# Two-layer trunk with attention, convolution and pooling branches and gated feed-forward

A Trainium2 kernel in Tile, and a series of changes to it. Each change is traced through the code, then its result is given.

The kernel streams every weight in one fixed list, `ORDER`: `load_to` issues chained loads on the sync queue into `raw` and `rawt` tiles, `split_to` makes `hi` and `lo` pairs from them, and `take` walks the list and hands out the next pair. Items of kind `ada` are multiplied on the Tensor engine while `take` passes them; items of kind `adt` and `pre` are put on `due`, and `run_due` works them off on the Vector engine and elsewhere. Each of the two layers makes the convolution, attention and pooling branches, mixes them, adds the `wout` product to `xres`, normalises, runs the `up` and `down` feed-forward and normalises again. Small closures in `todo`, `bg`, `later` and `unfinished` put scaling and end steps between the large products. Slots of tagged pools and the recorded reads and writes of each tile order the engines.

## The inputs

The reference program's inputs, by name, type and shape:

~~~text
x: float32 [1, 256, 1024]
c: float32 [1, 1024]
ctx: float32 [1, 256, 1024]
c_ctx: float32 [1024]
w_ada: float32 [2, 1024, 6144]
b_ada: float32 [2, 6144]
w_in: float32 [2, 1024, 7680]
b_in: float32 [2, 7680]
q_gain: float32 [2, 128]
k_gain: float32 [2, 128]
conv_dw_w: float32 [2, 31, 1024]
conv_dw_b: float32 [2, 1024]
conv_ln_g: float32 [2, 1024]
conv_ln_b: float32 [2, 1024]
conv_pw_w: float32 [2, 1024, 1024]
conv_pw_b: float32 [2, 1024]
pool_w: float32 [2, 4, 256, 256]
pool_scale: float32 [2, 1024]
w_out: float32 [2, 1024, 1024]
b_out: float32 [2, 1024]
ln1_g: float32 [2, 1024]
ln1_b: float32 [2, 1024]
ln2_g: float32 [2, 1024]
ln2_b: float32 [2, 1024]
w_up: float32 [2, 1024, 5632]
ffn_dw_w: float32 [2, 3, 2816]
ffn_dw_b: float32 [2, 2816]
w_down: float32 [2, 2816, 1024]
~~~

## The kernel

This version passes the check below. Parts that the changes do not touch are left out, as marked.

~~~python
from contextlib import ExitStack
import concourse.bass as bass
import concourse.tile as tile
from concourse import mybir
from concourse._compat import with_exitstack
F32 = mybir.dt.float32
F32R = mybir.dt.float32r
AF = mybir.ActivationFunctionType
ALU = mybir.AluOpType
AX = mybir.AxisListType
P = 128
DEPTH = 2
D = 1024
KT = 8
SEQ = 256
NTOK = 512
NH = 8
HD = 128
DFF = 2816
FT = 22
KTAPS = 31
Q_END, K_END, V_END = 1024, 1280, 1536
CONV_END, POOL_END = 3584, 4608
ALPHA = float((2 * DEPTH) ** 0.25)
LN_EPS = 1e-5
RMS_EPS = 1e-6
WINDOWS = (2, 4, 8, 16)
CH = 1024
NW = 5
NRAW = 5
NRAWT = 3
LA = 8
LA0 = 14
NCP = 6
NWARM = 16
LS = 3
NSLOT = 55
HOLD = 3
NFF = 3
S3 = (1, 0)
PV3 = (0, 0)
QLATE = 2
FLUSH = (13, 14)
LATER = 1
HEAD_AT = (0, 1, 2, 4, 5, 7, 9, 10)
MIX_AT = 4
GRP = 3
GATES = ((0, 2), (0, 5), (1, 2), (1, 5))
TAPS_LATER = 60
NTAPS = ((10, 6, 10, 1000), (12, 7, 11, 1000))
_VEC = [
    ("b_in", 60), ("b_ada", 48), ("dw_b", 8), ("cln_g", 8), ("cln_b", 8), ("pw_b", 8),
    ("pscale", 8), ("b_out", 8), ("ln1_g", 8), ("ln1_b", 8), ("ln2_g", 8), ("ln2_b", 8),
    ("fdw_b", 22), ("fdw_w", 66), ("dw_w", 248),
]
VOFF = {}
_o = 0
for _n, _w in _VEC:
    VOFF[_n] = _o
    _o += _w
NV = _o
_ADA = {(0, "mix"): ((0, 2),), (0, "up"): ((0, 5),), (1, "conv"): ((1, 2),), (1, "up"): ((1, 5),)}
_ADT = {(0, "mix"): ((0, 4), (0, 3)), (0, "up"): ((1, 1),), (0, "down"): ((1, 0), (1, 4), (1, 3))}
PRE = [("conv", 1, j, h) for j in range(8) for h in range(2)] + [("kv", 1, k) for k in range(4)]
PRE += [("q", 1, c, k) for c in range(2) for k in range(4)]
def _spread(main, extra):
    res, n = [], 0
    for i, x in enumerate(main):
        res.append(x)
        while n < len(extra) and n * len(main) < (i + 1) * len(extra):
            res.append(extra[n])
            n += 1
    return res
def weight_order(l):
    o = [("conv", l, j, h) for j in range(8) for h in range(2)]
    o += [("kv", l, k2) for k2 in range(4)]
    o += [("q", l, c, k2) for c in range(2) for k2 in range(4)]
    for n in range(16):
        b, i = (("g0", "g2", "pool")[n % 3], n // 3) if n < 12 else ("g1", n - 12)
        o += [(b, l, 2 * i), (b, l, 2 * i + 1)]
        if n >= MIX_AT and (n - MIX_AT) % 3 == 0 and n - MIX_AT < 12:
            o.append(("plw", l, (n - MIX_AT) // 3))
    o += [("pw", l, c) for c in range(8)]
    ada = {
        ph: [("ada", a, m, k) for a, m in _ADA.get((l, ph), ()) for k in range(KT)] for ph in ("mix", "conv", "up")
    }
    adt = {ph: [("adt", a, m, c) for a, m in _ADT.get((l, ph), ()) for c in range(KT)] for ph in ("mix", "up", "down")}
    o = o[:GRP] + ada["conv"] + o[GRP:20] + _spread(o[20:], _spread(ada["mix"], adt["mix"]) if l == 0 else [])
    o += [("wout", 0, h, p) for h in range(2) for p in range(4)] if l == 0 else [("wout", 1, k) for k in range(KT)]
    up = [("up", l, j, h) for j in range(FT) for h in range(2)]
    o += up[:GRP] + ada["up"] + _spread(up[GRP:], _spread([("pre",) + it for it in PRE if l == 0], adt["up"]))
    if l == 0:
        down = [("down", 0, h, p) for h in range(2) for p in range(FT // 2)]
        o += _spread(down[:-HOLD - 2], adt["down"]) + down[-HOLD - 2:]
    else:
        o += [("down", 1, k) for k in range(FT)]
    return o
def full_order():
    first = [[("ad0", 0, q, k) for k in range(KT)] for q in range(4)]
    xs = [[("x", 0, 2 * q), ("x", 0, 2 * q + 1)] for q in range(4)]
    o = weight_order(0)
    conv = [x for x in o if x[0] == "conv"][:NCP]
    res = first[0] + xs[0] + conv[:2] + first[1][:4] + conv[2:3] + first[1][4:] + conv[3:4] + xs[1]
    res += first[2][:4] + conv[4:5] + first[2][4:] + conv[5:6] + xs[2] + xs[3] + first[3]
    return res + [x for x in o if x not in conv] + weight_order(1)
ORDER = full_order()
def width(it):
    if it[0] in ("x", "pre"):
        return 0
    if it[0] in ("plw", "ad0"):
        return 512
    return 1024
# ... lines 113 to 116 left out
NWST = _o
OFFSET.update((("pre",) + it, OFFSET[it]) for it in PRE)
@with_exitstack
def trunk(ctx: ExitStack, tc: tile.TileContext, xT, xn, cT, crow, wst, vec, brow, grow, rows, bgate, rope, icnt, ident, out):
    nc = tc.nc
    V, A, G, PE, SP = nc.vector, nc.scalar, nc.gpsimd, nc.tensor, nc.sync
    const = ctx.enter_context(tc.tile_pool(name="const", bufs=1))
    wp = ctx.enter_context(tc.tile_pool(name="wp", bufs=NW))
    sp = ctx.enter_context(tc.tile_pool(name="sp", bufs=1))
    st = ctx.enter_context(tc.tile_pool(name="st", bufs=4))
    dp = ctx.enter_context(tc.tile_pool(name="dp", bufs=1, space=bass.MemoryType.DRAM))
    pmm = ctx.enter_context(tc.tile_pool(name="pmm", bufs=4, space=bass.MemoryType.PSUM))
    pax = ctx.enter_context(tc.tile_pool(name="pax", bufs=3, space=bass.MemoryType.PSUM))
    pad = ctx.enter_context(tc.tile_pool(name="pad", bufs=1, space=bass.MemoryType.PSUM))
    cnt = [0]
    def uid(name):
        cnt[0] += 1
        return f"{name}{cnt[0]}"
    def S(dt=F32, name="s"):
        return sp.tile([P, 512], dt, tag="s", name=uid(name), bufs=NSLOT)
    halves = {}
    def ST(T, dt=F32, name="s"):
        if T > SEQ:
            return S(dt, name)
        if (name, dt) in halves:
            return halves.pop((name, dt))[:, SEQ:]
        t = S(dt, name)
        halves[name, dt] = t
        return t[:, :SEQ]
    strict = [True]
    def pin(ins):
        return tc.keep_in_program_order(ins) if strict else ins
    def mmb():
        return pmm.tile([P, 512], F32, tag="mm", name=uid("mm"))
    def aux():
        return pax.tile([P, 512], F32, tag="ax", name=uid("ax"))
    def sm(w, name, bufs=None):
        return st.tile([P, w], F32, tag=f"sm_{name}", name=uid(name), bufs=bufs)
    ID = const.tile([P, P], F32, name="ID")
    ct = const.tile([P, KT, 2], F32, name="ct")
    A.dma_start(ct, cT.rearrange("p (k s) -> p k s", s=2))
    A.dma_start(ID, ident)
    vt = [const.tile([P, NV], F32, name=f"vt{l}") for l in range(DEPTH)]
    A.dma_start(vt[0], vec[0])
    ic = const.tile([P, 4, 2, 8], F32, name="ic")
    mhalf = const.tile([P, 4], F32, name="mhalf")
    V.memset(mhalf, -0.5)
    def col(l, name, j, n=1):
        o = VOFF[name] + j
        return vt[l][:, o:o + n]
    loads = []
    def load(dst, src, behind=True):
        i = SP.dma_start(dst, src).ins
        if behind and loads:
            tc.add_manual_dep(
                i, loads[-1].name, mybir.DependencyInfo(mybir.DependencyClass.NoSync, mybir.DependencyReason.DATA),
                reason="order of loads",
            )
        loads.append(i)
# ... lines 176 to 182 left out
    def side(i):
        return sides[0] - LA <= i <= sides[-1]
    scr = {}
    ahead = [([j for j in others if j > i] + [len(ORDER) - 1] * LS)[LS - 1] for i in range(len(ORDER))]
    def load_to(i):
        while nxt["load"] <= min(i, len(ORDER) - 1):
# ... lines 189 to 205 left out
            if it[0] in ("adt", "pre") or (not side(nxt["load"]) and nxt["load"] % (NRAW + NRAWT) >= NRAW):
                t = wp.tile([P, CH], F32, tag="rawt", name=f"rawt{nxt['load']}", bufs=NRAWT)
            else:
                t = wp.tile([P, CH], F32, tag="raw", name=f"raw{nxt['load']}", bufs=NRAW)
# ... lines 210 to 212 left out
    def split_to(i):
        while nxt["split"] <= min(i, len(ORDER) - 1):
# ... lines 215 to 229 left out
            hi = wp.tile([P, CH], F32R, tag="hi", name=f"hi{n}")
            lo = wp.tile([P, CH], F32R, tag="lo", name=f"lo{n}")
# ... lines 232 to 237 left out
    def take(it):
        while True:
            i = nxt["use"]
            nxt["use"] += 1
            load_to(i + (LA0 if strict else LA))
            split_to(i if strict or only else ahead[i])
            if ORDER[i][0] not in ("ada", "adt", "pre") and unfinished:
                unfinished[0][0] -= 1
                if not unfinished[0][0]:
                    unfinished.pop(0)[1]()
            if ORDER[i] == it:
                return raw.pop(it) if it[0] == "ad0" else split.pop(it)
            if ORDER[i][0] == "ada":
                ada(*ORDER[i][1:])
            elif ORDER[i][0] in ("adt", "pre"):
                due.append(ORDER[i])
    def take_ada():
        while ORDER[nxt["use"]][0] in ("ada", "adt", "pre"):
            i = nxt["use"]
            nxt["use"] += 1
            load_to(i + LA)
            if ORDER[i][0] == "ada":
                ada(*ORDER[i][1:])
            else:
                due.append(ORDER[i])
        while unfinished:
            unfinished.pop(0)[1]()
    def split_on():
        only.clear()
        split_to(ahead[nxt["use"] - 1])
    sc = const.tile([P, KT, 32], F32, name="sc")
# ... lines 269 to 273 left out
    def row_tiles(src, name):
        res = []
        for h in range(2):
            res.append(S(name=name))
            load(res[h], src[:, h * 512:(h + 1) * 512].to_broadcast([P, 512]), False)
        return res
    def param_row(l, i):
        n = l * 5 + i
        return row_tiles(rows[n:n + 1, :], "prow")
    unfinished = []
    due = []
    def ada(l, m, k):
        w = raw.pop(("ada", l, m, k))
        if k == 0:
            ada_ps[l, m] = pad.tile([P, 256], F32, tag="ad", name=uid("ad"))
# ... lines 289 to 293 left out
        if k == KT - 1:
            del ada_ps[l, m]
            row = sm(256, "adarow", bufs=1)
            if (l, m) in GATES:
                V.tensor_tensor(row, ps, bias_of.pop((l, m))[:, :256], op=ALU.add)
                gate_row[l, m] = dp.tile([2, D], F32, name=uid("grow"))
# ... lines 300 to 307 left out
    cb = const.tile([P, 2, D], F32, name="cb")
    prod = const.tile([P, D], F32, name="prod")
    def adt(l, m, c):
        w = raw.pop(("adt", l, m, c))
        n = 2 if l == 0 or m < 2 else 1
        if c == 0:
            mods[l, m] = const.tile([P, KT, 2], F32, name=f"mod{l}_{m}")
            if n == 1:
                G.memset(mods[l, m], 0.0)
        for s in range(n):
            tc.keep_in_program_order(V.tensor_tensor_reduce(
                prod, w, cb[:, s], 1.0, col(l, "b_ada", m * 8 + c), ALU.mult, ALU.add, mods[l, m][:, c, s:s + 1],
            ))
    def run_due(n):
        for _ in range(min(n, len(due))):
            it = due.pop(0)
            (adt if it[0] == "adt" else pre)(*it[1:])
    def pre(*it):
        r = raw.pop(("pre",) + it)
        hi = wp.tile([P, CH], F32R, tag="hi", name=uid("prehi"))
# ... lines 328 to 330 left out
        scr[it] = dp.tile([P, CH], F32, name=uid("scr"))
        load(scr[it], r, False)
    def ada_end(l, m, row):
# ... lines 334 to 336 left out
        mt = const.tile([P, KT, 2], F32, name=f"mod{l}_{m}")
# ... lines 338 to 344 left out
    def bc2(c):
        return c.unsqueeze(2).to_broadcast([P, KT, 2])
# ... lines 347 to 352 left out
    def part(hl, a, b):
        if isinstance(hl[0], tuple):
            return tuple(x[a // 512][:, a % 512:a % 512 + b - a] for x in hl)
        return hl[0][:, a:b], hl[1][:, a:b]
    def lo_of(src, hi, T, name="l"):
        lo = ST(T, F32R, name + "lo")
        V.tensor_tensor(lo[:, :T], src[:, :T], hi[:, :T].bitcast(F32), op=ALU.subtract)
        return lo
    def hilo(src, T, name="x"):
        hi = ST(T, F32R, name + "hi")
        A.activation(hi[:, :T], src[:, :T], AF.Copy)
        return hi, lo_of(src, hi, T, name)
# ... lines 365 to 377 left out
    def v3(t, ns):
        return t[:, :ns * SEQ].rearrange("p (s t) -> p s t", s=ns)
    def half(s):
        return slice(s * SEQ, (s + 1) * SEQ)
    def mmB(w, src, T, ps=None, s=None):
        ps = mmb() if ps is None else ps
        a, b = (0, T) if s is None else (s * SEQ, (s + 1) * SEQ)
        mm3(ps[:, a:b], [(part(w, k * P, (k + 1) * P), part(src[k], a, b)) for k in range(len(src))])
        return ps
    def mm_by_k(its, src, ks, T, s=None):
        a, b = (0, T) if s is None else (s * SEQ, (s + 1) * SEQ)
        for k in ks:
            for w, ps in its:
                mm3(ps[:, a:b], [(part(w, k * P, (k + 1) * P), part(src[k], a, b))], first=(k == 0), last=(k == KT - 1))
    class Norm:
        def __init__(self):
            self.nat, self.stats = {}, {}
        def feed(self, i, s, pair):
# ... lines 396 to 403 left out
            for tt in range(2):
                if (s, tt) not in self.stats:
                    self.stats[s, tt] = st.tile([P, 4, 6], F32, tag="bst", name=uid("bst"), bufs=5)
                V.bn_stats(self.stats[s, tt][:, i, :], a[:, tt * 256:(tt + 1) * 256])
        def norm(self, s):
            mv = sm(4, "mv")
            for tt in range(2):
                V.bn_aggr(mv[:, 2 * tt:2 * tt + 2], self.stats[s, tt].rearrange("p a b -> p (a b)"))
            ve, rs = sm(2, "ve"), sm(2, "lrs")
            V.tensor_scalar(ve, mv.rearrange("p (t x) -> p t x", x=2)[:, :, 1], LN_EPS, None, op0=ALU.add)
            G.tensor_tensor(rs, ve, mhalf[:, :2], op=ALU.pow)
            nm = sm(2, "nm")
            V.scalar_tensor_tensor(
                nm, mv.rearrange("p (t x) -> p t x", x=2)[:, :, 0], -1.0, rs, op0=ALU.mult, op1=ALU.mult,
            )
            for i in range(4):
                n = self.nat[i, s]
                for tt in range(2):
                    if i % 2:
                        A.activation(
                            n[:, half(tt)], n[:, half(tt)], AF.Identity, scale=rs[:, tt:tt + 1], bias=nm[:, tt:tt + 1],
                        )
                    else:
                        V.tensor_scalar(
                            n[:, half(tt)], n[:, half(tt)], mv[:, 2 * tt:2 * tt + 1], rs[:, tt:tt + 1],
                            op0=ALU.subtract, op1=ALU.mult,
                        )
# ... lines 431 to 437 left out
    class Residual:
        def __init__(self, gates, res):
            self.gates, self.res, self.stats, self.mv = gates, res, {}, {}
        def evict(self, tt, h, ps):
# ... lines 442 to 444 left out
            if tt not in self.stats:
                self.stats[tt] = st.tile([P, 4, 6], F32, tag="bst", name=uid("bst"), bufs=5)
# ... lines 447 to 454 left out
        def norm(self, tt):
            mv, rs = self.moments(tt)
            nm = sm(1, "nm")
            V.scalar_tensor_tensor(nm, mv[:, 0:1], -1.0, rs, op0=ALU.mult, op1=ALU.mult)
            a, b = self.res[tt]
            V.tensor_scalar(a, a, mv[:, 0:1], rs, op0=ALU.subtract, op1=ALU.mult)
            A.activation(b, b, AF.Identity, scale=rs, bias=nm)
# ... lines 462 to 470 left out
        def modulated(self, s, sA, sB, hs, T):
            for i in range(4):
                a = self.back(i, s)
                for c2 in range(2):
                    c = 2 * i + c2
                    if c not in hs:
                        hs[c] = ST(T, F32R, "hh"), ST(T, F32R, "hl")
                    hh, hl = hs[c]
                    src = a[:, half(c2)]
                    A.activation(hh[:, half(s)], src, AF.Identity, scale=sA[:, c, s:s + 1], bias=sB[:, c, s:s + 1])
                    t = ST(SEQ, name="h32")
                    V.tensor_scalar(
                        t[:, :SEQ], src, sA[:, c, s:s + 1], sB[:, c, s:s + 1], op0=ALU.mult, op1=ALU.add,
                    )
                    V.tensor_tensor(hl[:, half(s)], t[:, :SEQ], hh[:, half(s)].bitcast(F32), op=ALU.subtract)
        def scaled(self, tts, g, b):
            def one(x, h):
                tc.keep_in_program_order(V.scalar_tensor_tensor(x, x, ALPHA, g[h], op0=ALU.mult, op1=ALU.mult))
                tc.keep_in_program_order(V.tensor_tensor(x, x, b[h], op=ALU.add))
            return [lambda x=self.res[tt][h], h=h: one(x, h) for tt in tts for h in range(2)]
    def affine(l, name, shift, scale, tag):
        sA = const.tile([P, KT, 2], F32, name=f"sA{tag}")
        sB = const.tile([P, KT, 2], F32, name=f"sB{tag}")
        V.tensor_scalar(sA, scale, 1.0, None, op0=ALU.add)
        V.tensor_tensor(sB, sA, bc2(col(l, name + "_b", 0, 8)), op=ALU.mult)
        V.tensor_tensor(sB, sB, shift, op=ALU.add)
        V.tensor_tensor(sA, sA, bc2(col(l, name + "_g", 0, 8)), op=ALU.mult)
        return sA, sB
    def gate_tiles(l, m):
        return [row_tiles(gate_row[l, m][s:s + 1, :], "gate") for s in range(1 if l else 2)]
    def token_products(l, kind, src, r, between, after):
        nk = len(src)
        def mm(ps, k, tt, w, o):
            mm3(ps, [(part(src[k], tt * P, (tt + 1) * P), part(w, o, o + 512))], first=(k == 0), last=(k == nk - 1))
        if l == 0:
            for h in range(2):
                pss = [mmb() for _ in range(4)]
                its = [(kind, 0, h, p) for p in range(nk // 2)]
                n = len(its) - (HOLD if h else 1)
                for p in range(n):
                    w = take(its[p])
                    for tt in range(4):
                        for x in range(2):
                            mm(pss[tt], 2 * p + x, tt, w, x * 512)
                    run_due(2)
                ws = [take(it) for it in its[n:]]
                for tt in range(4):
                    for p, w in zip(range(n, len(its)), ws):
                        for x in range(2):
                            mm(pss[tt], 2 * p + x, tt, w, x * 512)
                    r.evict(tt, h, pss[tt])
                    if h:
                        r.norm(tt)
                        if tt == 1:
                            between()
        else:
            pss = [[mmb() for _ in range(2)] for _ in range(2)]
            its = [(kind, 1, k) for k in range(nk)]
            n = nk - (HOLD if kind == "wout" else NW)
            for k in range(n):
                w = take(its[k])
                for tt in range(2):
                    for h in range(2):
                        mm(pss[tt][h], k, tt, w, h * 512)
            ws = [take(it) for it in its[n:]]
            for tt in range(2):
                for h in range(2):
                    for k, w in zip(range(n, nk), ws):
                        mm(pss[tt][h], k, tt, w, h * 512)
                    r.evict(tt, h, pss[tt][h])
                after(tt)
    for m in range(2):
        mods[0, m] = const.tile([P, KT, 2], F32, name=f"mod0_{m}")
    one_p = const.tile([P, KT, 2], F32, name="one_p")
# ... lines 545 to 547 left out
    def ad0(q, ks):
        for k in ks:
            w = take(("ad0", 0, q, k))
            if k == 0:
                ad0_ps[q] = pad.tile([P, 256], F32, tag="ad", name=uid("ad"))
# ... lines 553 to 556 left out
    def ad0_end(q):
# ... lines 558 to 562 left out
        for m in (1, 0):
            o = 64 * (1 - m)
            pin(V.tensor_tensor(
                mods[0, m][:, hk, :], pt[:, o:o + 64].rearrange("p (j x) -> p j x", j=2)[:, :, 0:2],
                col(0, "b_ada", m * 8 + 2 * q, 2).unsqueeze(2).to_broadcast([P, 2, 2]), op=ALU.add,
            ))
        pin(V.tensor_scalar(one_p[:, hk, :], mods[0, 1][:, hk, :], 1.0, None, op0=ALU.add))
    def scaled(q):
        for k in (2 * q, 2 * q + 1):
            hi, h32, lo = S(F32R, name="hi"), S(name="h32"), S(F32R, name="xlo")
            for s in range(2):
                sh, sl = mods[0, 0][:, k, s:s + 1], one_p[:, k, s:s + 1]
                pin(A.activation(hi[:, half(s)], xr[k][:, half(s)], AF.Identity, scale=sl, bias=sh))
                pin(V.tensor_scalar(h32[:, half(s)], xr[k][:, half(s)], sl, sh, op0=ALU.mult, op1=ALU.add))
            pin(V.tensor_tensor(lo, h32, hi.bitcast(F32), op=ALU.subtract))
            hT.append((hi, lo))
    def conv_take(*ns):
        for n in ns:
            it = ("conv", 0, n // 2, n % 2)
            convpre[it] = take(it), mmb() if n < 4 else aux()
    def conv_mm(q, *ns):
        mm_by_k([convpre["conv", 0, n // 2, n % 2] for n in ns], hT, (2 * q, 2 * q + 1), NTOK)
    ad0(0, range(8))
    ad0_end(0)
    warm = aux()
    for _ in range(NWARM):
        pin(PE.matmul(warm[:, :P], ID, ID, start=True, stop=True))
    scaled(0)
    conv_take(0, 1)
    conv_mm(0, 0)
# ... lines 593 to 598 left out
    conv_take(3)
    scaled(1)
    conv_mm(0, 3)
    ad0(2, range(4))
# ... lines 603 to 608 left out
    conv_take(5)
    scaled(2)
    conv_mm(0, 5)
    conv_mm(1, 5)
# ... lines 613 to 615 left out
    ad0_end(3)
    scaled(3)
    conv_mm(2, 5)
    conv_mm(3, *range(NCP))
# ... lines 620 to 622 left out
    for l in range(DEPTH):
        last = l == DEPTH - 1
        ns = 1 if last else 2
        T = ns * SEQ
        nt = T // P
        mixctx = ExitStack()
        mp = mixctx.enter_context(tc.tile_pool(name=f"mix{l}", bufs=1))
        bg = []
        def run_bg(phase):
            with tc.high_priority(offset=-TAPS_LATER):
                for _ in range(min(NTAPS[l][phase], len(bg))):
                    bg.pop(0)()
        gl, H = {}, {}
        cln = Norm()
        def taps(j):
            def first():
                H[j] = ST(T, name="H")
                A.activation(
                    H[j][:, :T], gl[j][:, :T], AF.Identity, scale=col(l, "dw_w", 15 * 8 + j), bias=col(l, "dw_b", j),
                )
            def tap(k):
                d = k - 15
                a, b = max(0, -d), min(SEQ, SEQ - d)
                h, g = v3(H[j], ns), v3(gl[j], ns)
                V.scalar_tensor_tensor(
                    h[:, :, a:b], g[:, :, a + d:b + d], col(l, "dw_w", k * 8 + j), h[:, :, a:b], op0=ALU.mult, op1=ALU.add,
                )
            fs = [first]
            for k in range(KTAPS):
                if k != 15:
                    fs.append(lambda k=k: tap(k))
            return fs
        def cfeed(j):
            for s in range(ns):
                cln.feed(j // 2, s, (H[j - 1], H[j]))
        if l == 1:
            convpre = {it: (w, mmb()) for it, (w, _) in convpre.items()}
            mm_by_k(convpre.values(), hT, range(KT), T)
        for j in range(8):
            pa, pg = (
                convpre[it][1] if it in convpre else mmB(take(it), hT, T) for it in (("conv", l, j, 0), ("conv", l, j, 1))
            )
            sg = ST(T, name="sg")
            A.activation(sg[:, :T], pg[:, :T], AF.Sigmoid, bias=col(l, "b_in", 12 + 8 + j))
            gl[j] = ST(T, name="gl")
            V.scalar_tensor_tensor(
                gl[j][:, :T], pa[:, :T], col(l, "b_in", 12 + j), sg[:, :T], op0=ALU.add, op1=ALU.mult,
            )
            if j % 2:
                for f0, f1 in zip(taps(j - 1), taps(j)):
                    bg += [f0, f1]
                bg.append(lambda j=j: cfeed(j))
            run_bg(0)
            if j == 3:
                gr = mp.tile([P, 4, P], F32, name="gr")
# ... lines 678 to 680 left out
                gc = mp.tile([P, 2, 2, 2, P], F32, name="gc")
                for a in range(2):
                    for b in range(2):
                        G.tensor_tensor(
                            gc[:, a, b], rt[:, b], gr[:, 2 * a + b:2 * a + b + 1, :].to_broadcast([P, 2, P]), op=ALU.mult,
                        )
                if l == 0:
                    load(vt[1], vec[1])
                    load(ic, icnt.to_broadcast([P, 64]).rearrange("p (g e t) -> p g e t", g=4, e=2))
                    load(cb, crow.to_broadcast([P, 2 * D]).rearrange("p (s d) -> p s d", s=2))
            if l == 0 and j == 6:
                A.activation(cb, cb, AF.Silu)
            if j == LATER:
                while later:
                    later.pop(0)()
        def natural(its, boff, nts):
            bq = mp.tile([P, 512], F32, tag="bq", name=uid("bq"), bufs=1)
            load(bq, brow[l:l + 1, boff:boff + 512].to_broadcast([P, 512]))
            pss = [mmb() for _ in range(nts)]
            for k2, it in enumerate(its):
                w = take(it)
# ... lines 702 to 714 left out
        def rotate(x, cg, sgn, o):
            b = S(name="rotb")
            b4 = b.rearrange("p (a h d) -> p a h d", a=2, h=2)
            if len(x.shape) == 3:
                b4 = b.rearrange("p (h d) -> p h d", h=4)
            lo, hi = (slice(None),) * (len(x.shape) - 1) + (slice(0, 64),), (slice(None),) * (len(x.shape) - 1) + (slice(64, P),)
            G.tensor_tensor(b4[lo], x[hi], sgn[lo], op=ALU.mult)
            G.tensor_tensor(b4[hi], x[lo], sgn[hi], op=ALU.mult)
            V.tensor_tensor(o, x, cg, op=ALU.mult)
            V.tensor_tensor(o, o, b4, op=ALU.add)
        kT = []
        pss, bq = natural([("kv", l, k2) for k2 in range(4)], 1024, 4)
        knat, vnat = [S(name="nat") for _ in range(2)], [S(name="nat") for _ in range(2)]
        for tt, ps in enumerate(pss):
            for d, n in enumerate((knat, vnat)):
                V.tensor_tensor(
                    n[tt // 2][:, (tt % 2) * 256:(tt % 2 + 1) * 256], ps[:, d * 256:(d + 1) * 256],
                    bq[:, d * 256:(d + 1) * 256], op=ALU.add,
                )
        krot = []
        for tp in range(2):
            ss = squares(knat[tp], 4)
            rs = sm(4, "krs")
            V.tensor_scalar(ss, ss, 1.0 / HD, RMS_EPS, op0=ALU.mult, op1=ALU.add)
            G.tensor_tensor(rs, ss, mhalf, op=ALU.pow)
            kn = S(name="kn")
            for i in range(4):
                A.activation(kn[:, i * HD:(i + 1) * HD], knat[tp][:, i * HD:(i + 1) * HD], AF.Copy, scale=rs[:, i:i + 1])
            o = S(name="rot")
            if tp == 0:
# ... lines 745 to 748 left out
            else:
# ... lines 750 to 752 left out
                )
            krot.append(o)
        if PV3[l]:
            vnat = [hilo(v, 512, "v") for v in vnat]
# ... lines 757 to 809 left out
        def attn_probs(h):
            kv = h // 4
            hh = h % 4
            res = {}
            for qt in range(2):
                r = rq[h // 4, qt][:, hh:hh + 1]
                s_ps = aux()
                mm_maybe(s_ps, [((qT[h], qt * P, (qt + 1) * P), (kT[kv], 0, 512))])
                p = S(name="p")
                softmax(p, s_ps, r)
                res[qt] = (p, 0, (0, 1, 2, 3))
            if not last:
                s_ps = aux()
                p = S(name="p")
                for q2 in range(2):
                    mm_maybe(s_ps[:, half(q2)], [((qT[h], (2 + q2) * P, (3 + q2) * P), (kT[kv], 256, 512))])
                for q2 in range(2):
                    softmax(p[:, half(q2)], s_ps[:, half(q2)], rq[h // 4, 2 + q2][:, hh:hh + 1])
                    res[2 + q2] = (p, q2 * 256, (2, 3))
            return res
# ... lines 830 to 841 left out
        def attn_out(h, pts):
# ... lines 843 to 849 left out
            m = ST(T, name="m")
            V.tensor_tensor(m[:, :T], o[:, :T], gate.pop((0, h))[:, :T], op=ALU.mult)
            mt[h] = m
        mt = {}
        gate = {}
        def gates(b, c):
            ps = mmB(take((f"g{b}", l, c)), hT, T)
            g = ST(T, name=f"g{b}")
            A.activation(g[:, :T], ps[:, :T], AF.Sigmoid, bias=col(l, "b_in", 36 + 8 * b + c))
            gate[b, c] = g
        def madd(c, src):
            V.tensor_tensor(mt[c][:, :T], mt[c][:, :T], src[:, :T], op=ALU.add)
        def pooled(g):
            w = 2 << g
            res = []
            for c2 in range(2):
                ps = mmB(take(("pool", l, 2 * g + c2)), hT, T)
                u = mp.tile([P, 2, 272], F32, tag="pu", name=uid("pu"), bufs=2)
                V.memset(u[:, :ns, 0:8], 0.0)
                V.memset(u[:, :ns, 264:272], 0.0)
                A.activation(u[:, :ns, 8:264], v3(ps, ns), AF.Identity, bias=col(l, "b_in", 28 + 2 * g + c2))
                cur = u
                for lev in range(g + 1):
                    a = 1 << lev
                    nx = mp.tile([P, 2, 272], F32, tag="pl", name=uid("pl"), bufs=3)
                    lo, hi = a, 272 - (a if lev else 0)
                    sh0, sh1 = (-1, 0) if lev == 0 else (-a // 2, a // 2)
                    V.tensor_tensor(
                        nx[:, :ns, lo:hi], cur[:, :ns, lo + sh0:hi + sh0], cur[:, :ns, lo + sh1:hi + sh1], op=ALU.add,
                    )
                    cur = nx
# ... lines 881 to 884 left out
                for s in range(ns):
# ... lines 886 to 888 left out
                    V.tensor_tensor(oe, oe, ue, op=ALU.subtract)
                res.append(hilo(o, T, "po"))
            return res
        def mixed(g, pl):
            w = take(("plw", l, g))
            for c2 in range(2):
                c = 2 * g + c2
                ps = mmb()
                mm3(
                    ps[:, :T],
                    [(part(w, k * 256 + c2 * P, k * 256 + c2 * P + P), part(pl[k], 0, T)) for k in range(2)],
                )
                t = ST(T, name="mx")
                V.scalar_tensor_tensor(
                    t[:, :T], ps[:, :T], col(l, "pscale", c), gate.pop((2, c))[:, :T], op0=ALU.mult, op1=ALU.mult,
                )
                madd(c, t)
        state, pls = {}, {}
        for n in range(16):
            if pend:
                q_transpose(*pend.pop(0))
            i, b = (n // 3, (0, 2, "pool")[n % 3]) if n < 12 else (n - 12, 1)
            if b == "pool":
                pls[i] = pooled(i)
            else:
                gates(b, 2 * i)
                gates(b, 2 * i + 1)
            for h in range(NH):
                at = HEAD_AT[h]
                if n == at + 2:
                    attn_out(h, state.pop(h))
                elif n == at + 1:
                    state[h] = attn_turn(state[h])
                elif n == at:
                    state[h] = attn_probs(h)
            if n >= MIX_AT and (n - MIX_AT) % 3 == 0 and n - MIX_AT < 12:
                mixed((n - MIX_AT) // 3, pls.pop((n - MIX_AT) // 3))
            run_due(2)
            run_bg(2 if n < FLUSH[l] else 3)
        for s in range(ns):
            cln.norm(s)
        cT_ = []
        for i in range(4):
            a = [cln.back(i, s) for s in range(ns)]
            for c2 in range(2):
                c = 2 * i + c2
                hi, sf = ST(T, F32R, "ch"), ST(T, name="cs")
                for t in (hi, sf):
                    for s in range(ns):
                        A.activation(
                            t[:, half(s)], a[s][:, half(c2)], AF.Silu, scale=col(l, "cln_g", c), bias=col(l, "cln_b", c),
                        )
                cT_.append((hi, lo_of(sf, hi, T, "c")))
        mT = []
        if l == 0:
            xres = [[], [], [], []]
        its = [(take(("pw", l, c)), mmb()) for c in range(GRP)]
        mm_by_k(its, cT_, range(KT), T)
        todo = []
        if l == 1:
            gates, ob = gate_tiles(l, 2), param_row(l, 0)
            g, b = param_row(0, 3), param_row(0, 4)
        for c in range(8):
            ps = its[c][1] if c < GRP else mmB(take(("pw", l, c)), cT_, T)
            if l == 0:
                xres[c // 2].append(S(name="x"))
                load(xres[c // 2][-1], xn[c // 2 * P:(c // 2 + 1) * P, c % 2 * 512:(c % 2 + 1) * 512], False)
            t = ST(T, name="pwo")
            V.scalar_tensor_tensor(
                t[:, :T], ps[:, :T], col(l, "pw_b", c), gate.pop((1, c))[:, :T], op0=ALU.add, op1=ALU.mult,
            )
            madd(c, t)
            mT.append(hilo(mt[c], T, "m"))
            run_due(len(due))
            if l == 1 and c == GRP:
                for h in range(2):
                    V.tensor_tensor(ob[h], gates[0][h], ob[h], op=ALU.mult)
                    V.scalar_tensor_tensor(b[h], b[h], ALPHA, ob[h], op0=ALU.mult, op1=ALU.add)
                todo = r.scaled((0, 1), g, b)
            elif todo:
                todo.pop(0)()
        mixctx.close()
        if l == 0:
            gates, ob = gate_tiles(l, 2), param_row(l, 0)
            for s in range(2):
                for h in range(2):
                    t = S(name="gb")
                    V.tensor_tensor(t, gates[s][h], ob[h], op=ALU.mult)
                    for tt in (2 * s, 2 * s + 1):
                        x = xres[tt][h]
                        V.scalar_tensor_tensor(x, x, ALPHA, t, op0=ALU.mult, op1=ALU.add)
        else:
            assert not todo
        while unfinished:
            unfinished.pop(0)[1]()
        aff = affine(l, "ln1", mods[l, 3], mods[l, 4], f"m{l}")
        r = Residual(gates, xres)
        hs = {}
        up = [(j, h) for j in range(2) for h in range(2)][:GRP]
        if ns == 2:
            token_products(l, "wout", mT, r, lambda: None, None)
            only.append(1)
            r.modulated(0, *aff, hs, T)
            ws = [take(("up", l, j, h)) for j, h in up]
            take_ada()
            its = [(w, mmb()) for w in ws]
            hT2 = [hs[k] for k in range(KT)]
            mm_by_k(its, hT2, range(KT), T, 0)
            r.modulated(1, *aff, hs, T)
            split_on()
            mm_by_k(its, hT2, range(KT), T, 1)
        else:
            token_products(l, "wout", mT, r, None, r.norm)
            only.append(1)
            ws = [take(("up", l, j, h)) for j, h in up]
            take_ada()
            r.modulated(0, *aff, hs, T)
            split_on()
            hT2 = [hs[k] for k in range(KT)]
            its = [(w, mmb()) for w in ws]
            mm_by_k(its, hT2, range(KT), T)
        upps = {x: ps for x, (_, ps) in zip(up, its)}
        g, b = param_row(l, 1), param_row(l, 2)
        todo = [lambda h=h: V.tensor_scalar(b[h], b[h], ALPHA, None, op0=ALU.mult) for h in range(2)]
        todo += r.scaled(range(nt), g, b)
        ffctx = ExitStack()
        fp = ffctx.enter_context(tc.tile_pool(name=f"ff{l}", bufs=1))
        act = {}
        for j in range(FT):
            pa = upps.get((j, 0)) or mmB(take(("up", l, j, 0)), hT2, T)
            pu = upps.get((j, 1)) or mmB(take(("up", l, j, 1)), hT2, T)
            acc = fp.tile([P, 512], F32, tag="acc", name=uid("acc"), bufs=3)
            A.activation(
                acc[:, :T], pa[:, :T], AF.Identity, scale=col(l, "fdw_w", FT + j), bias=col(l, "fdw_b", j),
            )
            a3, p3 = v3(acc, ns), v3(pa, ns)
            V.scalar_tensor_tensor(
                a3[:, :, 1:], p3[:, :, :-1], col(l, "fdw_w", j), a3[:, :, 1:], op0=ALU.mult, op1=ALU.add,
            )
            V.scalar_tensor_tensor(
                a3[:, :, :-1], p3[:, :, 1:], col(l, "fdw_w", 2 * FT + j), a3[:, :, :-1], op0=ALU.mult, op1=ALU.add,
            )
            run_due(1)
            if j >= 2 and todo:
                todo.pop(0)()
            A.activation(acc[:, :T], acc[:, :T], AF.Silu)
            V.tensor_tensor(acc[:, :T], acc[:, :T], pu[:, :T], op=ALU.mult)
            if j < NFF and not last:
                hi = fp.tile([P, 512], F32R, tag="ah", name=uid("ah"), bufs=NFF)
                lo = fp.tile([P, 512], F32R, tag="al", name=uid("al"), bufs=NFF)
            else:
                hi, lo = ST(T, F32R, "ah"), ST(T, F32R, "al")
            A.activation(hi[:, :T], acc[:, :T], AF.Copy)
            V.tensor_tensor(lo[:, :T], acc[:, :T], hi[:, :T].bitcast(F32), op=ALU.subtract)
            act[j] = (hi, lo)
            run_due(2)
        r = Residual(gate_tiles(l, 5), xres)
        acts = [act[j] for j in range(FT)]
        if not last:
            hs = {}
            def between():
                pass
            token_products(l, "down", acts, r, between, None)
            run_due(len(due))
            aff = affine(l, "ln2", mods[1, 0], mods[1, 1], "n")
            convpre = {}
            only.append(1)
            for j in range(GRP):
                it = ("conv", 1, j // 2, j % 2)
                convpre[it] = take(it), None
            take_ada()
            r.modulated(0, *aff, hs, NTOK)
            split_on()
            hT = [hs[k] for k in range(KT)]
            later.append(lambda r=r, aff=aff, hs=hs: r.modulated(1, *aff, hs, NTOK))
        else:
            g, b = param_row(1, 3), param_row(1, 4)
            def finish(tt):
                mv, rs = r.moments(tt)
                for h in range(2):
                    t, o = S(name="tg"), S(name="o")
                    V.scalar_tensor_tensor(t, xres[tt][h], mv[:, 0:1], g[h], op0=ALU.subtract, op1=ALU.mult)
                    V.scalar_tensor_tensor(o, t, rs, b[h], op0=ALU.mult, op1=ALU.add)
                    (SP, A)[h].dma_start(out[tt * P:(tt + 1) * P, h * 512:(h + 1) * 512], o)
            token_products(l, "down", acts, r, None, finish)
        ffctx.close()
def _tiles(w):
    import numpy as np
    k, n = w.shape
    return np.ascontiguousarray(w.reshape(k // P, P, n).transpose(1, 0, 2)).reshape(P, -1)
def _lay_out(inp):
# ... lines 1080 to 1084 left out
    x = np.concatenate([a["x"][0], a["ctx"][0]], axis=0)
    xT = np.ascontiguousarray(x.T.reshape(KT, P, NTOK))
    c2 = np.stack([a["c"][0], a["c_ctx"]], axis=1)
    cT = np.ascontiguousarray(c2.reshape(KT, P, 2).transpose(1, 0, 2)).reshape(P, 2 * KT)
    wst = []
    for it in ORDER:
# ... lines 1091 to 1093 left out
        if kind == "ad0":
            w = a["w_ada"][l][P * it[3]:P * (it[3] + 1)]
            w = np.concatenate([w[:, D * m + 256 * it[2]:D * m + 256 * (it[2] + 1)] for m in (1, 0)], axis=1)
        elif kind == "ada":
            w = a["w_ada"][l][P * it[3]:P * (it[3] + 1), D * it[2]:D * (it[2] + 1)]
        elif kind == "adt":
            w = np.ascontiguousarray(a["w_ada"][l][:, D * it[2] + P * it[3]:D * it[2] + P * (it[3] + 1)].T)
        elif kind == "plw":
            w = a["pool_w"][l, it[2]]
        elif kind == "pw":
            w = a["conv_pw_w"][l][:, P * it[2]:P * (it[2] + 1)]
        elif kind in ("wout", "down"):
            w = a["w_out" if kind == "wout" else "w_down"][l]
            w = w[256 * it[3]:256 * (it[3] + 1), 512 * it[2]:512 * (it[2] + 1)] if l == 0 else w[P * it[2]:P * (it[2] + 1)]
        elif kind == "up":
            o = it[3] * DFF + it[2] * P
            w = a["w_up"][l][:, o:o + P]
        else:
# ... lines 1112 to 1115 left out
            else:
                o = {"conv": V_END, "pool": CONV_END, "g0": POOL_END, "g1": POOL_END + D, "g2": POOL_END + 2 * D}[kind]
                o += it[2] * P + (it[3] * D if kind == "conv" else 0)
                w = win[:, o:o + P]
        wst.append(_tiles(w).reshape(-1))
    def cols(v):
        return np.ascontiguousarray(v.reshape(-1, P).T)
    names = {
        "b_ada": "b_ada", "dw_b": "conv_dw_b", "cln_g": "conv_ln_g", "cln_b": "conv_ln_b", "pw_b": "conv_pw_b",
        "pscale": "pool_scale", "b_out": "b_out", "ln1_g": "ln1_g", "ln1_b": "ln1_b", "ln2_g": "ln2_g",
        "ln2_b": "ln2_b", "fdw_b": "ffn_dw_b", "fdw_w": "ffn_dw_w", "dw_w": "conv_dw_w", "b_in": "b_in",
    }
    vec = np.stack([
# ... lines 1129 to 1135 left out
    rows = np.stack([a[n][l] for l in range(DEPTH) for n in ("b_out", "ln1_g", "ln1_b", "ln2_g", "ln2_b")])
    bgate = np.zeros((len(GATES), 4, 32, 256), np.float32)
    for i, (l, m) in enumerate(GATES):
        bgate[i, :, :2] = a["b_ada"][l][D * m:D * (m + 1)].reshape(4, 1, 256)
# ... lines 1140 to 1145 left out
    C = np.concatenate([co, co], axis=1)
# ... lines 1147 to 1156 left out
def kernel(**inputs):
# ... lines 1158 to 1162 left out
    for name, arr in _lay_out(inputs).items():
        arr = np.ascontiguousarray(arr)
        arrays[f"in_{name}"] = arr
        args.append(nc.dram_tensor(f"in_{name}", arr.shape, mybir.dt.from_np(arr.dtype), kind="ExternalInput").ap())
    args.append(nc.dram_tensor("out_x", (SEQ, D), F32, kind="ExternalOutput").ap())
# ... lines 1168 to 1172 left out
~~~

## The check

Each version is built for the chip and then run in the instruction-level simulator with its race detector on. The run must end, and the outputs must be finite and agree with the reference within bounds. A version can fail by a data race (a PSUM bank conflict among them), a semaphore race, a deadlock, NaN or inf, wrong values, a read of memory that it has not written, or a refusal by the build. The simulator fills memory that was never written with NaN and refuses most reads of bytes that still belong to an earlier tile. Tile gives a tile its slot at its first write; tiles of one tag take their slots in the order in which the code first writes them, while other ready work may be reordered; a deadlock over slots is found when the kernel is built.

## Change 1, to the kernel above

This one passes the check and is taken as given; some later changes start from it.

~~~diff
--- before.py
+++ after.py
@@ -59,8 +59,8 @@
     VOFF[_n] = _o
     _o += _w
 NV = _o
-_ADA = {(0, "mix"): ((0, 2),), (0, "up"): ((0, 5),), (1, "conv"): ((1, 2),), (1, "up"): ((1, 5),)}
-_ADT = {(0, "mix"): ((0, 4), (0, 3)), (0, "up"): ((1, 1),), (0, "down"): ((1, 0), (1, 4), (1, 3))}
+_ADA = {(0, "mix"): ((0, 2), (0, 4), (0, 3)), (0, "up"): ((0, 5),), (1, "conv"): ((1, 2),), (1, "up"): ((1, 5),)}
+_ADT = {(0, "up"): ((1, 1),), (0, "down"): ((1, 0), (1, 4), (1, 3))}
 PRE = [("conv", 1, j, h) for j in range(8) for h in range(2)] + [("kv", 1, k) for k in range(4)]
 PRE += [("q", 1, c, k) for c in range(2) for k in range(4)]
 def _spread(main, extra):
@@ -84,8 +84,8 @@
     ada = {
         ph: [("ada", a, m, k) for a, m in _ADA.get((l, ph), ()) for k in range(KT)] for ph in ("mix", "conv", "up")
     }
-    adt = {ph: [("adt", a, m, c) for a, m in _ADT.get((l, ph), ()) for c in range(KT)] for ph in ("mix", "up", "down")}
-    o = o[:GRP] + ada["conv"] + o[GRP:20] + _spread(o[20:], _spread(ada["mix"], adt["mix"]) if l == 0 else [])
+    adt = {ph: [("adt", a, m, c) for a, m in _ADT.get((l, ph), ()) for c in range(KT)] for ph in ("up", "down")}
+    o = o[:GRP] + ada["conv"] + _spread(o[GRP:], ada["mix"])
     o += [("wout", 0, h, p) for h in range(2) for p in range(4)] if l == 0 else [("wout", 1, k) for k in range(KT)]
     up = [("up", l, j, h) for j in range(FT) for h in range(2)]
     o += up[:GRP] + ada["up"] + _spread(up[GRP:], _spread([("pre",) + it for it in PRE if l == 0], adt["up"]))
@@ -637,8 +637,8 @@
         def taps(j):
             def first():
                 H[j] = ST(T, name="H")
-                A.activation(
-                    H[j][:, :T], gl[j][:, :T], AF.Identity, scale=col(l, "dw_w", 15 * 8 + j), bias=col(l, "dw_b", j),
+                V.tensor_scalar(
+                    H[j][:, :T], gl[j][:, :T], col(l, "dw_w", 15 * 8 + j), col(l, "dw_b", j), op0=ALU.mult, op1=ALU.add,
                 )
             def tap(k):
                 d = k - 15
@@ -688,8 +688,6 @@
                     load(vt[1], vec[1])
                     load(ic, icnt.to_broadcast([P, 64]).rearrange("p (g e t) -> p g e t", g=4, e=2))
                     load(cb, crow.to_broadcast([P, 2 * D]).rearrange("p (s d) -> p s d", s=2))
-            if l == 0 and j == 6:
-                A.activation(cb, cb, AF.Silu)
             if j == LATER:
                 while later:
                     later.pop(0)()
@@ -923,7 +921,6 @@
                     state[h] = attn_probs(h)
             if n >= MIX_AT and (n - MIX_AT) % 3 == 0 and n - MIX_AT < 12:
                 mixed((n - MIX_AT) // 3, pls.pop((n - MIX_AT) // 3))
-            run_due(2)
             run_bg(2 if n < FLUSH[l] else 3)
         for s in range(ns):
             cln.norm(s)
@@ -939,6 +936,8 @@
                             t[:, half(s)], a[s][:, half(c2)], AF.Silu, scale=col(l, "cln_g", c), bias=col(l, "cln_b", c),
                         )
                 cT_.append((hi, lo_of(sf, hi, T, "c")))
+        if l == 0:
+            A.activation(cb, cb, AF.Silu)
         mT = []
         if l == 0:
             xres = [[], [], [], []]
@@ -959,7 +958,6 @@
             )
             madd(c, t)
             mT.append(hilo(mt[c], T, "m"))
-            run_due(len(due))
             if l == 1 and c == GRP:
                 for h in range(2):
                     V.tensor_tensor(ob[h], gates[0][h], ob[h], op=ALU.mult)
@@ -995,11 +993,9 @@
             hT2 = [hs[k] for k in range(KT)]
             mm_by_k(its, hT2, range(KT), T, 0)
             r.modulated(1, *aff, hs, T)
-            split_on()
             mm_by_k(its, hT2, range(KT), T, 1)
         else:
             token_products(l, "wout", mT, r, None, r.norm)
-            only.append(1)
             ws = [take(("up", l, j, h)) for j, h in up]
             take_ada()
             r.modulated(0, *aff, hs, T)
~~~

## Change 2, to the kernel above

~~~diff
--- before.py
+++ after.py
@@ -688,8 +688,6 @@
                     load(vt[1], vec[1])
                     load(ic, icnt.to_broadcast([P, 64]).rearrange("p (g e t) -> p g e t", g=4, e=2))
                     load(cb, crow.to_broadcast([P, 2 * D]).rearrange("p (s d) -> p s d", s=2))
-            if l == 0 and j == 6:
-                A.activation(cb, cb, AF.Silu)
             if j == LATER:
                 while later:
                     later.pop(0)()
@@ -923,7 +921,6 @@
                     state[h] = attn_probs(h)
             if n >= MIX_AT and (n - MIX_AT) % 3 == 0 and n - MIX_AT < 12:
                 mixed((n - MIX_AT) // 3, pls.pop((n - MIX_AT) // 3))
-            run_due(2)
             run_bg(2 if n < FLUSH[l] else 3)
         for s in range(ns):
             cln.norm(s)
~~~

The change removes the Silu activation applied to `cb` in layer 0 and the `run_due(2)` call in the sixteen-step mixing loop. Two things are to be checked: whether `cb` holds the Silu of the conditioning vector when `adt` multiplies by it, and whether the three `rawt` slots are freed in time for the ordered loads when `due` is first drained in the `pw` loop.

`load(cb, crow.to_broadcast([P, 2 * D])...)` fills `cb` at `j == 3`, and the removed `A.activation(cb, cb, AF.Silu)` was its only other writer. Each `V.tensor_tensor_reduce(prod, w, cb[:, s], ...)` in `adt` therefore sums weights times c in place of c times sigmoid(c). At c near zero that is a factor of two. The sums are `mods[0, 4]`, `mods[0, 3]`, `mods[1, 1]`, `mods[1, 0]`, `mods[1, 4]` and `mods[1, 3]`, and all of them go into `affine` as scales and shifts.

Fourteen `adt` items stand in `due` when the `pw` loop first drains it, with three `rawt` slots, and the later `adt` loads come behind the fourth in tag `rawt`. A reduce reads its own weight tile, `cb` and a column of `vt[0]`, and writes `prod` and `mods`. It takes no data from the mixing products, but `keep_in_program_order` puts it behind the Vector instruction traced before it, which for the first reduce is the subtract that makes the `lo` of `mT[0]`. The `pw` and mixing weights load into `raw` tiles with `behind` false, so they do not wait for the fourth `adt` load; that instruction can run, the reduce follows once its weight has landed, and `rawt` slots come free.

The kernel builds and ends with finite outputs made from wrong modulations.

Verdict: it gives wrong values.

Result: the version gave wrong values.

~~~text
output 0 (1, 256, 1024): relative error 3.800e-01 (under 2e-2 is asked for); farthest at (0, 114, 855): 0.33256760239601135 for 4.297739028930664
~~~

## Change 3, on top of change 1

~~~diff
--- before.py
+++ after.py
@@ -993,9 +993,11 @@
             hT2 = [hs[k] for k in range(KT)]
             mm_by_k(its, hT2, range(KT), T, 0)
             r.modulated(1, *aff, hs, T)
+            split_on()
             mm_by_k(its, hT2, range(KT), T, 1)
         else:
             token_products(l, "wout", mT, r, None, r.norm)
+            only.append(1)
             ws = [take(("up", l, j, h)) for j, h in up]
             take_ada()
             r.modulated(0, *aff, hs, T)
@@ -1025,8 +1027,6 @@
                 a3[:, :, :-1], p3[:, :, 1:], col(l, "fdw_w", 2 * FT + j), a3[:, :, :-1], op0=ALU.mult, op1=ALU.add,
             )
             run_due(1)
-            if j >= 2 and todo:
-                todo.pop(0)()
             A.activation(acc[:, :T], acc[:, :T], AF.Silu)
             V.tensor_tensor(acc[:, :T], acc[:, :T], pu[:, :T], op=ALU.mult)
             if j < NFF and not last:
@@ -1048,13 +1048,11 @@
             run_due(len(due))
             aff = affine(l, "ln2", mods[1, 0], mods[1, 1], "n")
             convpre = {}
-            only.append(1)
             for j in range(GRP):
                 it = ("conv", 1, j // 2, j % 2)
                 convpre[it] = take(it), None
             take_ada()
             r.modulated(0, *aff, hs, NTOK)
-            split_on()
             hT = [hs[k] for k in range(KT)]
             later.append(lambda r=r, aff=aff, hs=hs: r.modulated(1, *aff, hs, NTOK))
         else:
~~~

The change restores `split_on` and `only.append(1)` around the `up` products, removes the `todo` pops from the feed-forward loop, and removes `only.append(1)` and `split_on` around the takes of layer 1's first `conv` weights. Two things are to be checked: whether `xres` carries the `ln1` scale and shift before the `down` residual is added, and whether splits running past the `ada` items get `hi`, `lo` and `raw` slots.

`r.norm(tt)` after `wout` leaves each tile of `xres` as (x - mean) * rs and nothing more. The `ln1` gain, the shift and `ALPHA` come from `todo`: two closures that scale `b`, and `r.scaled(range(nt), g, b)` with eight in layer 0, ten in all. The removed `todo.pop(0)()` was the only line that called them. `r = Residual(gate_tiles(l, 5), xres)` then takes the bare tiles as the residual of `down`, and layer 1's `todo = []` drops the list. The six closures of layer 1 are lost the same way. Even with unit gain, `ALPHA` is 4 ** 0.25 = 1.414, so the norm after `down` sees residual and product in the wrong proportion.

`split_on()` in layer 0 now clears `only`, so the layer-1 `conv` takes look ahead: three pairs held and three asked for, against `NW = 5`. The sixth waits for products of the first, which need `hT` and banks but not the sixth pair. The `ada` items between use raw tiles alone. No circle closes, and the run ends with finite, wrong outputs.

Verdict: it gives wrong values.

Result: the version gave wrong values.

~~~text
output 0 (1, 256, 1024): relative error 7.308e-02 (under 2e-2 is asked for); farthest at (0, 188, 2): -0.3006035387516022 for 0.38210269808769226
~~~

## Change 4, to the kernel above

~~~diff
--- before.py
+++ after.py
@@ -978,7 +978,11 @@
                         x = xres[tt][h]
                         V.scalar_tensor_tensor(x, x, ALPHA, t, op0=ALU.mult, op1=ALU.add)
         else:
-            assert not todo
+            g, b = param_row(0, 3), param_row(0, 4)
+            for h in range(2):
+                V.tensor_tensor(ob[h], gates[0][h], ob[h], op=ALU.mult)
+                V.scalar_tensor_tensor(b[h], b[h], ALPHA, ob[h], op0=ALU.mult, op1=ALU.add)
+            r.scaled((0, 1), g, b)
         while unfinished:
             unfinished.pop(0)[1]()
         aff = affine(l, "ln1", mods[l, 3], mods[l, 4], f"m{l}")
@@ -987,7 +991,6 @@
         up = [(j, h) for j in range(2) for h in range(2)][:GRP]
         if ns == 2:
             token_products(l, "wout", mT, r, lambda: None, None)
-            only.append(1)
             r.modulated(0, *aff, hs, T)
             ws = [take(("up", l, j, h)) for j, h in up]
             take_ada()
@@ -995,7 +998,6 @@
             hT2 = [hs[k] for k in range(KT)]
             mm_by_k(its, hT2, range(KT), T, 0)
             r.modulated(1, *aff, hs, T)
-            split_on()
             mm_by_k(its, hT2, range(KT), T, 1)
         else:
             token_products(l, "wout", mT, r, None, r.norm)
~~~

The change replaces layer 1's `assert not todo` with a second fetch of `g` and `b`, a second update of `ob` and `b` and a call to `r.scaled`, and removes layer 0's `only.append(1)` and `split_on` around `up`. Two things are to be checked: whether layer 1's `xres` receives its scale and shift exactly once, and whether splits past the `ada` items get `hi`, `lo` and `raw` slots.

At `c == GRP` the layer-1 `pw` loop sets `todo = r.scaled((0, 1), g, b)`, four closures, and `todo.pop(0)()` at c = 4 to 7 calls all four. Each multiplies its tile by `ALPHA` and `g` and adds `b`. The added `r.scaled((0, 1), g, b)` only returns a new list of lambdas; the list is dropped and emits nothing. The second update of `ob` feeds a fresh `b` that no later line reads, since `g, b = param_row(l, 1), param_row(l, 2)` replaces the names, and `gates` is only read. `xres` is scaled once. The four extra row tiles need nothing but slots of tag `s`, and of the `NSLOT = 55` slots the earlier tiles that later products still need, `xres` (4), the `mT` pairs (8) and `gates` (2), hold 14.

In layer 0 `ws` holds three `up` pairs and `ahead` asks for three more, against `NW = 5`. The sixth waits for `mm_by_k(its, hT2, range(KT), T, 1)`, which needs `modulated` and banks, not that pair. The `ada` items free their `raw` tiles by their own products, and only two `rawt` loads lie between those three weights, with three slots.

Verdict: it passes the check.

Result: the version passed the check.

## Change 5, to the kernel above

~~~diff
--- before.py
+++ after.py
@@ -1029,8 +1029,6 @@
                 a3[:, :, :-1], p3[:, :, 1:], col(l, "fdw_w", 2 * FT + j), a3[:, :, :-1], op0=ALU.mult, op1=ALU.add,
             )
             run_due(1)
-            if j >= 2 and todo:
-                todo.pop(0)()
             A.activation(acc[:, :T], acc[:, :T], AF.Silu)
             V.tensor_tensor(acc[:, :T], acc[:, :T], pu[:, :T], op=ALU.mult)
             if j < NFF and not last:
@@ -1052,13 +1050,11 @@
             run_due(len(due))
             aff = affine(l, "ln2", mods[1, 0], mods[1, 1], "n")
             convpre = {}
-            only.append(1)
             for j in range(GRP):
                 it = ("conv", 1, j // 2, j % 2)
                 convpre[it] = take(it), None
             take_ada()
             r.modulated(0, *aff, hs, NTOK)
-            split_on()
             hT = [hs[k] for k in range(KT)]
             later.append(lambda r=r, aff=aff, hs=hs: r.modulated(1, *aff, hs, NTOK))
         else:
~~~

The change removes the `todo` pops from the feed-forward loop, and `only.append(1)` and `split_on` around the first `conv` weights taken for layer 1. Two things are to be checked: whether `xres` has been scaled and shifted by the `ln1` parameters before `Residual.evict` uses it for `down`, and whether splits running ahead past the `ada` items get `hi`, `lo` and `raw` slots.

In layer 0 `todo` gets two closures that multiply `b[h]` by `ALPHA` and eight from `r.scaled(range(nt), g, b)`. The feed-forward loop called one per step from `j >= 2`, twenty chances for ten entries, and no other line calls them. With the pops gone, `xres` keeps what `r.norm(tt)` wrote after `wout`, the bare normalised values. `Residual(gate_tiles(l, 5), xres)` hands these tiles to the `down` products, so the sum lacks `ALPHA` times gain and shift. `todo = []` in layer 1 throws the list away, and that layer's own six closures are never called either. `modulated` applies `sA` and `sB` itself, so the branch input is right and only the residual is wrong, by a factor of 1.414 for a unit gain and no shift.

For the `conv` weights of layer 1, `only` is now empty. Three pairs are held in `convpre` and three are split ahead, against five slots. The sixth waits for the first pair's products, which read `hT` and never the sixth; `ada` items use raw tiles directly and return them. The build passes, and the outputs are finite and wrong.

Verdict: it gives wrong values.

Result: the version gave wrong values.

~~~text
output 0 (1, 256, 1024): relative error 7.308e-02 (under 2e-2 is asked for); farthest at (0, 188, 2): -0.30060428380966187 for 0.38210269808769226
~~~

## Change 6, on top of change 1

~~~diff
--- before.py
+++ after.py
@@ -943,10 +943,6 @@
             xres = [[], [], [], []]
         its = [(take(("pw", l, c)), mmb()) for c in range(GRP)]
         mm_by_k(its, cT_, range(KT), T)
-        todo = []
-        if l == 1:
-            gates, ob = gate_tiles(l, 2), param_row(l, 0)
-            g, b = param_row(0, 3), param_row(0, 4)
         for c in range(8):
             ps = its[c][1] if c < GRP else mmB(take(("pw", l, c)), cT_, T)
             if l == 0:
@@ -958,16 +954,9 @@
             )
             madd(c, t)
             mT.append(hilo(mt[c], T, "m"))
-            if l == 1 and c == GRP:
-                for h in range(2):
-                    V.tensor_tensor(ob[h], gates[0][h], ob[h], op=ALU.mult)
-                    V.scalar_tensor_tensor(b[h], b[h], ALPHA, ob[h], op0=ALU.mult, op1=ALU.add)
-                todo = r.scaled((0, 1), g, b)
-            elif todo:
-                todo.pop(0)()
         mixctx.close()
+        gates, ob = gate_tiles(l, 2), param_row(l, 0)
         if l == 0:
-            gates, ob = gate_tiles(l, 2), param_row(l, 0)
             for s in range(2):
                 for h in range(2):
                     t = S(name="gb")
@@ -993,9 +982,11 @@
             hT2 = [hs[k] for k in range(KT)]
             mm_by_k(its, hT2, range(KT), T, 0)
             r.modulated(1, *aff, hs, T)
+            split_on()
             mm_by_k(its, hT2, range(KT), T, 1)
         else:
             token_products(l, "wout", mT, r, None, r.norm)
+            only.append(1)
             ws = [take(("up", l, j, h)) for j, h in up]
             take_ada()
             r.modulated(0, *aff, hs, T)
~~~

The change removes layer 1's residual-scaling steps from the `pw` loop along with `todo = []`, fetches `gates` and `ob` after the loop for both layers, and restores `split_on` and `only.append(1)` around `up`. Two things are to be checked: whether layer 1's `xres` carries layer 0's `ln2` scale and shift and the gated `b_out` before `wout` is added, and whether `todo` is empty at `assert not todo`.

After layer 0's `down`, `r.norm(tt)` leaves `xres` as (x - mean) * rs. In the version it starts from, the `pw` loop of layer 1 made `b` into `ALPHA` times `param_row(0, 4)` plus `gates[0]` times `ob`, and four closures set x to x * `ALPHA` * g + b. `rows` lists `ln2_g` and `ln2_b` at positions 3 and 4, and `b_out` at 0. The update of `b` and the four closures are gone. In layer 1, `gates, ob` are fetched, the `if l == 0` block is passed over, and the other branch holds only the assertion. `Residual(gates, xres)` therefore adds the `wout` products to tiles without `ALPHA` (1.414), without layer 0's `ln2` gain and shift, and without the gated `b_out`.

`todo` now keeps layer 0's feed-forward list: 2 + 8 = 10 closures. The pops at j = 2 to 21 are twenty chances, so the list is empty and `assert not todo` lets the build go on. The restored `split_on()` lets layer 0's splits run ahead again, and `only.append(1)` delays those of layer 1, both as in the kernel above. Nothing else stops the run, and layer 1's `ln1` normalises a wrong sum.

Verdict: it gives wrong values.

Result: the version gave wrong values.

~~~text
output 0 (1, 256, 1024): relative error 1.190e-01 (under 2e-2 is asked for); farthest at (0, 191, 695): -2.6672611236572266 for -3.7329602241516113
~~~
